# A change to a kernel

A Trainium2 kernel in raw Bass. Each change is traced through the code before it is run; then its result is given, and at the end why.

## The inputs

From the reference program:

~~~python
D_MODEL = 1024
BATCH = 1
SEQ = 512
DEPTH = 2
GRID_W = 64
CTX_LEN = 256
N_EVEN = (DEPTH + 1) // 2
N_ODD = DEPTH // 2
EPS = 1e-6
ROPE_BASE = 10000.0
RET_HEADS = 4
RET_DK = 128
RET_DV = 128
RET_CHUNK = 128
RET_QK = RET_HEADS * RET_DK
RET_VW = RET_HEADS * RET_DV
LRU_WIDTH = 512
LRU_BLOCKS = 8
LRU_BLOCK = LRU_WIDTH // LRU_BLOCKS
LRU_CONV = 4
LRU_C = 8.0
AB_SPLITS = (RET_QK, 2 * RET_QK, 2 * RET_QK + RET_VW, 2 * RET_QK + 2 * RET_VW,
             2 * RET_QK + 2 * RET_VW + LRU_WIDTH)
AB_IN = 2 * RET_QK + 2 * RET_VW + 2 * LRU_WIDTH
AB_MIX = RET_VW + LRU_WIDTH
MLA_HEADS = 16
MLA_NOPE = 64
MLA_ROPE = 32
MLA_V = 64
MLA_Q_RANK = 384
MLA_KV_RANK = 256
MLA_IN = MLA_Q_RANK + MLA_KV_RANK + MLA_ROPE
MLA_Q_BLOCK = 128
MLA_SCALE = (MLA_NOPE + MLA_ROPE) ** -0.5
MOE_GROUPS = 4
MOE_PER_GROUP = 8
MOE_EXPERTS = MOE_GROUPS * MOE_PER_GROUP
MOE_TOPK = 2
MOE_HIDDEN = 512
MOE_BLOCK = 128
kernel_name = 'hybrid_retention_rglru_mla_hmoe_dit'
~~~

The reference program's inputs, by name, type and shape:

~~~text
x: float32 [1, 512, 1024]
c: float32 [1, 1024]
ctx: float32 [1, 256, 1024]
c_ctx: float32 [1024]
ada_w: float32 [2, 1024, 6144]
ada_b: float32 [2, 6144]
norm_g: float32 [2, 2, 1024]
ab_w_in: float32 [1, 1024, 3072]
ab_w_out: float32 [1, 1024, 1024]
ret_decay_logit: float32 [1, 2, 4]
lru_conv_w: float32 [1, 4, 512]
lru_conv_b: float32 [1, 512]
lru_gate_w: float32 [1, 2, 2, 8, 64, 64]
lru_gate_b: float32 [1, 2, 2, 512]
lru_lambda: float32 [1, 2, 512]
mla_w_in: float32 [1, 1024, 672]
mla_q_norm_g: float32 [1, 384]
mla_kv_norm_g: float32 [1, 256]
mla_w_uq: float32 [1, 384, 1536]
mla_w_ukv: float32 [1, 256, 2048]
mla_w_out: float32 [1, 1024, 1024]
moe_group_w: float32 [2, 1024, 4]
moe_group_b: float32 [2, 4]
moe_expert_w: float32 [2, 1024, 32]
moe_expert_b: float32 [2, 32]
moe_w_gate: float32 [2, 32, 1024, 512]
moe_w_up: float32 [2, 32, 1024, 512]
moe_w_down: float32 [2, 32, 512, 1024]
final_norm_g: float32 [1024]
~~~

## The kernel

This version passes the check below. Parts that the changes do not touch are left out, as marked.

~~~python
import math
from contextlib import ExitStack
import numpy as np
import concourse.bass as bass
from concourse import mybir
F32 = mybir.dt.float32
I32 = mybir.dt.int32
ALU = mybir.AluOpType
ACT = mybir.ActivationFunctionType
AX = mybir.AxisListType.X
P = 128
DM = 1024
# ... lines 13 to 16 left out
KD = DM // P
# ... lines 18 to 33 left out
E = G * EPG
HID = 512
HT_N = HID // P
# ... lines 37 to 41 left out
    def __init__(self, eng, sem, base=0):
        self.eng, self.sem, self.n = eng, sem, base
# ... lines 44 to 62 left out
    def sem(self, name):
        self.sems.append(self.nc.alloc_semaphore(f"{self.tag}_{name}"))
        return self.sems[-1]
# ... lines 66 to 89 left out
def carve(space):
    used = [0]
    def piece(_name, shape):
        size = math.prod(shape[1:])
        part = space[:, used[0]:used[0] + size]
        used[0] += size
# ... lines 96 to 101 left out
class RowNorm:
# ... lines 103 to 111 left out
    def square(self, act, t):
        nc, col = self.nc, slice(t, t + 1)
# ... lines 114 to 121 left out
    def inverse(self, dve, link, t):
        col = slice(t, t + 1)
        dve.wait_ge(self.root_done, t + 1)
        refined_rsqrt(self.nc, link, self.rstd[:, col], self.root[:, col], self.ms[:, col], self.tmp[:, col])
class NormRoute(RowNorm):
    def __init__(self, nc, c, a, s, layer, sub, t0, x_half, h_out, h_stored, sb, logits, side, hT, ring):
        super().__init__(nc, c, a, s, t0, lambda eng, t: x_half(eng, 2 * t + 1), sb)
        self.layer, self.sub, self.h_out, self.h_stored, self.hT, self.ring = layer, sub, h_out, h_stored, hT, ring
        self.HB = len(h_stored)
        self.streams = range(1 if t0 else 2)
        S = len(self.streams)
# ... lines 133 to 139 left out
        self.cols = sb("ncols", [P, S, KD])
# ... lines 141 to 148 left out
    def columns(self, t):
        return slice(t % self.ring * P, (t % self.ring + 1) * P)
    def load(self, sp):
        a, layer = self.a, self.layer
        sp.dma_start(self.g[:], a["norm_g"][layer, self.sub:self.sub + 1, :]
                     .to_broadcast([P, DM])).then_inc(self.g_ready, 16)
        for st in self.streams:
            sp.dma_start(self.mb[:, st].rearrange("p r n -> p (r n)"),
                         self.c.mods[st, layer:layer + 1, self.sub * 3 * DM:(self.sub * 3 + 2) * DM]
                         .to_broadcast([P, 2 * DM])).then_inc(self.m_ready, 16)
        for st in self.streams:
            sp.dma_start(self.cols[:, st], self.c.mods[st, layer, self.sub * 3 * DM:(self.sub * 3 + 1) * DM]
                         .rearrange("(p k) -> p k", k=KD)).then_inc(self.cols_ready, 16)
        for part, name in ((slice(0, G), "moe_group"), (slice(G, ROUTES), "moe_expert")):
            n = part.stop - part.start
            sp.dma_start(self.rw[:, :, part], a[name + "_w"][layer].rearrange("(k p) n -> p k n", p=P)).then_inc(self.rw_ready, 16)
            sp.dma_start(self.rows_w[:, :, part], a[name + "_w"][layer].rearrange("(p k) n -> p k n", k=KD)).then_inc(self.cols_ready, 16)
            sp.dma_start(self.rb[:, part], a[name + "_b"][layer:layer + 1, :].to_broadcast([P, n])).then_inc(self.rw_ready, 16)
    def prepare(self, dve, link, eps=True):
        V = self.nc.vector
        S = len(self.streams)
# ... lines 170 to 177 left out
        for st in self.streams:
            product = self.hT[:, :, 0:ROUTES]
            link(V.tensor_tensor(product, self.rows_w[:], self.cols[:, st, :, None].to_broadcast([P, KD, ROUTES]), ALU.mult))
# ... lines 181 to 188 left out
        S = len(self.streams)
# ... lines 190 to 193 left out
    def scale(self, dve, t, half):
        cols = slice(half * 512, (half + 1) * 512)
# ... lines 196 to 199 left out
        self.nc.vector.tensor_tensor(self.h[:, t % self.HB, cols], self.c.X[:, self.t0 + t, cols],
                                     self.mb[:, self.stream(t), 1, cols], ALU.mult).then_inc(self.scaled, 1)
# ... lines 202 to 249 left out
        for half in range(2):
# ... lines 251 to 292 left out
def ab_project(nc, c, a, k, hT, rows, u, yT, space, gw, rest):
    with Scope(nc, "abp") as s:
        S = 2
# ... lines 296 to 310 left out
        R, I = ([RI[:, (2 * n + i) * TOK:(2 * n + i + 1) * TOK] for i in range(2)] for n in range(2))
# ... lines 312 to 326 left out
        ORDER = (2, 1, 4, 5, 3)
# ... lines 328 to 335 left out
        SR = len(sum_ring[0])
# ... lines 337 to 394 left out
        def ada_columns(r):
            l, part = divmod(r, PER)
            return l, slice(part * AC, (part + 1) * AC)
        def bias_rows(buf, st):
            return buf[st:P:32, :]
        def load_bias(eng, r, buf, ready):
            l, cols = ada_columns(r)
            for st in range(2):
                eng.dma_start(bias_rows(buf, st), a["ada_b"][l, cols].rearrange("(j n) -> j n", n=512)).then_inc(ready, 16)
        @block.sync
        def _(sp):
# ... lines 406 to 409 left out
            def ada_chunk(r, kk, buf, ready):
                l, cols = ada_columns(r)
                sp.dma_start(buf, a["ada_w"][l, :, cols].rearrange("(p k) n -> p k n", k=KD)[:, kk, :]).then_inc(ready, 16)
# ... lines 413 to 435 left out
            for dg in range(4):
                for half in range(2):
                    src = a["lru_gate_w"][0, dg // 2, dg % 2].rearrange("(c b) i j -> b i c j", b=2)
                    at = (half + dg % 2) % 2
                    sp.dma_start(gw[half * LB:(half + 1) * LB, dg // 2, :, at * LB:(at + 1) * LB],
                                 src[half]).then_inc(gw_ready, 16)
            sp.wait_ge(z_set, 1)
            cleared_to = 0
            for i in range(len(groups)):
# ... lines 445 to 466 left out
                if i in OUT_AT:
                    n = OUT_AT[i]
                    l, cols = ada_columns(ORDER[n])
                    sp.wait_ge(mod_done, n + 1)
                    for st in range(2):
                        sp.dma_start(c.mods[st, l, cols].rearrange("(j n) -> j n", n=512),
# ... lines 473 to 478 left out
        def _(pool):
# ... lines 480 to 502 left out
            for n, (b, lo) in enumerate((b, lo) for b in range(2) for lo in (0, L2)):
                pool.wait_ge(ev_act, C + (b + 1) * NT)
                xr = rows[:, b, CT + lo:CT + lo + L2, :].rearrange("p t (h two n) -> p t h two n", h=RH, two=2)
# ... lines 506 to 515 left out
        def _(pe):
            def ada_step(kk, buf):
                for j in range(4):
                    last = nc.tensor.matmul(aps[32 * j:32 * j + 32, :], sT[:, kk, :], buf[:, j * 512:(j + 1) * 512],
# ... lines 520 to 557 left out
            for i, (b, what) in enumerate(groups):
# ... lines 559 to 577 left out
                if i - C + 1 in BEFORE:
# ... lines 579 to 584 left out
                    for e, (o, m) in enumerate(PARTS):
                        for half in range(2):
                            ch = slice(half * LB, (half + 1) * LB)
# ... lines 588 to 670 left out
        def _(dve):
# ... lines 672 to 674 left out
            def ada_sum(n):
                r, kk = SUMMED[n // KD], n % KD
                buf = sum_ring[n >= KD][n % SR]
# ... lines 678 to 682 left out
                for st, total in enumerate(sums[r]):
                    s_col = sT[:, kk, st:st + 1]
                    if kk == 0:
                        last = V.tensor_scalar(total, buf, s_col, None, ALU.mult)
                    else:
                        last = V.scalar_tensor_tensor(out=total, in0=buf, scalar=s_col, in1=total, op0=ALU.mult, op1=ALU.add)
# ... lines 689 to 706 left out
            for n, lo in enumerate((0, NT // 2)):
                cols = slice(lo, lo + NT // 2)
                dve.wait_ge(root_done, n + 1)
                refined_rsqrt(nc, link, rstd[:, cols], root[:, cols], ms[:, cols], tmp[:, cols])
# ... lines 711 to 725 left out
            cols = mod_cols.rearrange("p n (j r) -> p r j n", r=32)
            V.tensor_copy(shift[:].rearrange("p s (j n) -> p s j n", j=2), cols[:, 0:2, 0:2, :]).then_inc(mod_ready, 1)
            for st in range(2):
                V.scalar_tensor_tensor(out=scale[:, st].rearrange("p (j n) -> p j n", j=2), in0=cols[:, st, 2:4, :], scalar=1.0,
# ... lines 730 to 800 left out
        s.sem(n) for n in ("ready", "io", "e_in", "e_out", "tchain", "lg_ready", "xi_done", "dm_done", "dcols"))
# ... lines 802 to 865 left out
def retention(nc, c, a, k, rows, qT, kT, w, w_ready, ms):
    ORDER = (list(range(NT)), list(range(CT))[::-1] + list(range(CT, NT))[::-1])
# ... lines 868 to 985 left out
def ab_output(nc, c, a, room, rows, yT, w, w_ready, ms, ew):
    with Scope(nc, "abo") as s:
        rT = rows[:, 2].rearrange("p t n -> p (t n)").rearrange("p (h n) -> p h n", h=RH)
        sg = rows[:, 3]
        used = carve(rows[:, 0:2].rearrange("p a t n -> p (a t n)"))
        tmp = [used(f"tmp{i}", [P, 512]) for i in range(2)]
# ... lines 992 to 1003 left out
        homes = {"njunk": used, "nh": used, "nmb": turned}
# ... lines 1005 to 1016 left out
        def _(sp):
            load_gates(sp, c, gate, gate_ready, 0, 0, 2)
            norm.load(sp)
# ... lines 1020 to 1095 left out
def add_gated(nc, dve, link, c, gate, t, half, t0, ps, tmp, mm, x_done):
    st = 1 if t0 + t < CT else 0
    n = 2 * t + half
    cols = slice(half * 512, (half + 1) * 512)
    dve.wait_ge(mm, n + 1)
    link(nc.vector.tensor_tensor(tmp[n % 2][:], ps[n % len(ps)][:], gate[:, st, cols], ALU.mult))
    nc.vector.tensor_tensor(c.X[:, t0 + t, cols], c.X[:, t0 + t, cols], tmp[n % 2][:], ALU.add).then_inc(x_done, 1)
    dve.wait_ge(x_done, n + 1)
def load_gates(sp, c, gate, ready, layer, sub, streams):
    for st in range(streams):
        sp.dma_start(gate[:, st], c.mods[st, layer:layer + 1, (sub * 3 + 2) * DM:(sub * 3 + 3) * DM]
                     .to_broadcast([P, DM])).then_inc(ready, 16)
PIECE = KD * HID
HOME_ROWS, HOME_W, HOME_Y = 4 * NT * QK, KD * DM, LT * TOK
def ab_layer(nc, c, a, k, home, room):
    with Scope(nc, "ab") as s:
# ... lines 1112 to 1124 left out
        pieces = [home[:, i * PIECE:(i + 1) * PIECE] for i in range(6)]
# ... lines 1126 to 1130 left out
def mla_inputs(nc, c, a, hT, k):
# ... lines 1132 to 1135 left out
    with Scope(nc, "mlain") as s:
# ... lines 1137 to 1164 left out
        def copy_out(eng_copy, eng_scale, i, kind, x, b):
            bank = ps[i % RB]
            if kind == "cq":
                return [eng_copy(p[:, x, :], bank[:, 0:QR])]
            if kind == "v":
                return [eng_copy(k.V[:, x, b * 512:(b + 1) * 512], bank[:])]
            if kind == "q":
                return [eng_copy(q[:, x, b * 512:(b + 1) * 512], bank[:])]
            if kind == "k":
# ... lines 1174 to 1207 left out
        def _(pe):
            wv = wkv[:].rearrange("p k (h two n) -> p k h two n", two=2, n=VD)
            def group(i):
                kind, x, b = groups[i]
# ... lines 1212 to 1214 left out
                if kind == "cq":
# ... lines 1216 to 1218 left out
                elif kind == "v":
# ... lines 1220 to 1222 left out
                elif kind == "q":
# ... lines 1224 to 1226 left out
                elif kind == "k":
# ... lines 1228 to 1285 left out
        def _(dve):
# ... lines 1287 to 1293 left out
            def inverse(n, lo, hi, width):
                cols = slice(lo, hi)
                dve.wait_ge(root_done, n)
                rms_rows(V, link, rstd[:, cols], root[:, cols], ms[:, cols], tmp[:, cols], width)
# ... lines 1298 to 1333 left out
def attention(nc, c, a, k):
# ... lines 1335 to 1342 left out
    with Scope(nc, "att") as s:
# ... lines 1344 to 1429 left out
        def _(dve):
# ... lines 1431 to 1437 left out
            def scale(n):
                i = slice(n % R, n % R + 1)
# ... lines 1440 to 1456 left out
def mla_output(nc, c, a, k, ew):
    L = NT - CT
    with Scope(nc, "mlao") as s:
# ... lines 1460 to 1472 left out
        def _(sp):
            norm.load(sp)
# ... lines 1475 to 1546 left out
def routing(nc, c, layer, t0, r, s, take, take_low, banks):
# ... lines 1548 to 1575 left out
        s.sem(n) for n in ("io_ready", "limit_set", "m_done", "pos_done", "rchain", "hots_done", "list_done", "counted", "listed"))
# ... lines 1577 to 1607 left out
    def vector(dve):
# ... lines 1609 to 1638 left out
            link(V.tensor_reduce(into, chosen.rearrange("p k (t e) -> p (k t) e", e=E), AX, ALU.add))
        of_expert(ioE, expert)
        dve.wait_ge(pos_done, 1)
        of_choice(pps.rearrange("p t e -> p (t e)")[:, None, :].to_broadcast([P, 2, T * E]), pos)
        link(V.tensor_reduce(cnt, cps.rearrange("p t e -> p e t"), AX, ALU.add))
        V.tensor_copy(r.cnt[:], cnt).then_inc(counted, 1)
        link(V.tensor_scalar(raw[:, 2 * T:], cnt, -1.0, 0.0, ALU.add, ALU.max))
        link(V.tensor_copy(whole[:], raw))
        link(V.tensor_scalar(shifted[:], whole[:], CAP.bit_length() - 1, None, ALU.arith_shift_right))
        link(V.tensor_copy(full, shifted[:]))
        link(V.tensor_tensor_scan(ends, onesE, blocks, 0.0, ALU.mult, ALU.add))
        link(V.tensor_tensor(starts, ends, blocks, ALU.subtract))
        link(V.scalar_tensor_tensor(out=starts, in0=starts, scalar=float(E - 1), in1=ioE,
                                    op0=ALU.add, op1=ALU.subtract))
        of_expert(starts, start)
        link(V.scalar_tensor_tensor(out=blk, in0=nb, scalar=0.0, in1=start, op0=ALU.is_gt, op1=ALU.mult))
        link(V.tensor_tensor(blk, blk, expert, ALU.add))
        link(V.tensor_tensor(blk, blk, nb, ALU.add))
        link(V.scalar_tensor_tensor(out=row, in0=nb, scalar=-float(CAP), in1=pos, op0=ALU.mult, op1=ALU.add))
        for k in range(2):
            half = slice(k * T, (k + 1) * T)
            link(V.tensor_tensor(blk_hot[:, half, :], iob[:, None, :].to_broadcast([P, T, NB]),
                                 blk[:, half, None].to_broadcast([P, T, NB]), ALU.is_equal))
            V.tensor_tensor(blk_hot[:, half, :], blk_hot[:, half, :], tokid[:, :, None].to_broadcast([P, T, NB]),
                            ALU.mult).then_inc(hots_done, 1)
            V.tensor_tensor(row_hot[:, half, :], iop[:, None, :].to_broadcast([P, T, P]),
                            row[:, half, None].to_broadcast([P, T, P]), ALU.is_equal).then_inc(hots_done, 1)
        link(V.scalar_tensor_tensor(out=r.slot[:, 0:2 * T], in0=blk, scalar=float(CAP), in1=row,
                                    op0=ALU.mult, op1=ALU.add))
        link(V.tensor_tensor(oute, ends[:, None, :].to_broadcast([P, OVB, E]),
                             iob[:, 0:OVB, None].to_broadcast([P, OVB, E]), ALU.is_le))
        link(V.tensor_reduce(ove[:, 0:OVB], oute, AX, ALU.add))
        link(V.tensor_scalar(ove[:, 0:OVB], ove[:, 0:OVB], float(E - 1), None, ALU.min))
        link(V.tensor_copy(ove[:, OVB:OVB + 1], ends[:, E - 1:E]))
        link(V.tensor_copy(r.more[:, 0:OVB + 1], ove))
        dve.wait_ge(list_done, 1)
        V.tensor_scalar(r.tok[:, 0:NB], lps, float(NONE), limit[:, 0:1], ALU.add, ALU.min).then_inc(listed, 1)
    return Routing(gpsimd, tensor, vector, counted, listed)
SLOTS = 3
class ExpertWeights:
    def __init__(self, nc, a, layer, early, freed=(), late=None, y_space=None):
        self.a, self.layer, self.early, self.freed, self.late, self.y_space = a, layer, early, freed, late, y_space
# ... lines 1681 to 1687 stand in the diff
            self.buf[kind, q] = space.rearrange("p (k n) -> p k n", k=HT_N if kind == "d" else KD)
    def place(self, pieces):
        for kind, q in pieces:
            shape = [P, HT_N, DM] if kind == "d" else [P, KD, HID]
            self.buf[kind, q] = self.scope.sb(f"w{kind}{q}", shape, side="right")
    def place_rest(self):
# ... lines 1694 to 1709 stand in the diff
    def load_freed(self, sp):
        for kind, q, _space in self.freed:
            self.load(sp, kind, q, q)
    def rows_stored(self, eng, tiles):
        for stored in self.h_stored:
            eng.wait_ge(stored, 16 * (tiles // 2))
    def close(self):
        self.scope.__exit__(None, None, None)
class Further:
    def __init__(self, sync, gpsimd, tensor, scalar, vector):
        self.sync, self.gpsimd, self.tensor, self.scalar, self.vector = sync, gpsimd, tensor, scalar, vector
def further_blocks(nc, c, a, layer, t0, r, s, buf, before):
    T = NT - t0
    OVB = T * 2 - 1
    wg, wu, wd, idx, spare, xg, xT, sg, h, hT, y, xps, gps, ups, hps, yps = buf
    w_ready, idx_done, x_ready, xtr, xt, gu, sg_done, h_done, htr, ht, down, y_done, stored = (
        s.sem(n) for n in ("m_w_ready", "m_idx_done", "m_x_ready", "m_xtr", "m_xt", "m_gu", "m_sg_done", "m_h_done",
                           "m_htr", "m_ht", "m_down", "m_y_done", "m_stored"))
    wg_e = a["moe_w_gate"][layer].rearrange("e (k p) n -> e p k n", p=P)
    wu_e = a["moe_w_up"][layer].rearrange("e (k p) n -> e p k n", p=P)
    wd_e = a["moe_w_down"][layer].rearrange("e (k p) n -> e p k n", p=P)
    ys = c.ys.rearrange("(b p) n -> b p n", p=P)
    def asked(eng):
        return eng.value_load(r.more[0:1, OVB:OVB + 1], min_val=0, max_val=OVB)
    def sync(sp):
        num = asked(sp)
        with sp.If(num > 0):
            before.weights(sp)
            with sp.Fori(0, OVB) as b:
                with sp.If(b < num):
                    e = sp.value_load(r.more[0:1, bass.ds(b, 1)], min_val=0, max_val=E - 1)
                    sp.dma_start(wg[:], wg_e[bass.ds(e, 1)].rearrange("o p k n -> (o p) k n")).then_inc(w_ready, 16)
                    sp.dma_start(wu[:], wu_e[bass.ds(e, 1)].rearrange("o p k n -> (o p) k n")).then_inc(w_ready, 16)
                    sp.dma_start(wd[:], wd_e[bass.ds(e, 1)].rearrange("o p k n -> (o p) k n")).then_inc(w_ready, 16)
                    sp.wait_ge(y_done, b + 1)
                    sp.dma_start(ys[bass.ds(b + E, 1)].rearrange("o p n -> (o p) n"), y[:]).then_inc(stored, 16)
    def gpsimd(pool):
        num = asked(pool)
        with pool.If(num > 0):
            before.rows(pool)
            with pool.Fori(0, OVB) as b:
                with pool.If(b < num):
                    nc.gpsimd.tensor_copy(idx[:], r.tok[:, bass.ds(b + E, 1)]).then_inc(idx_done, 1)
                    pool.wait_ge(idx_done, b + 1)
                    nc.gpsimd.tensor_tensor(spare[:], spare[:], spare[:], ALU.add)
                    nc.gpsimd.indirect_dma_start(xg[:], None, c.h_rows[:, :],
                                                 bass.IndirectOffsetOnAxis(idx[:], 0), bounds_check=TOK - 1,
                                                 oob_is_err=False).then_inc(x_ready, 16)
                    pool.wait_ge(stored, b * 16 + 16)
    def tensor(pe):
        num = asked(pe)
        with pe.If(num > 0):
            with pe.Fori(0, OVB) as b:
                with pe.If(b < num):
# ... lines 1764 to 1775 left out
                    for k in range(HT_N):
# ... lines 1777 to 1779 left out
                    for half in range(2):
                        for k in range(HT_N):
                            last = nc.tensor.matmul(yps[half][:], hT[:, k, :],
                                                    wd[:, k, half * 512:(half + 1) * 512],
                                                    start=(k == 0), stop=(k == HT_N - 1))
# ... lines 1785 to 1798 left out
                    dve.wait_ge(xtr, b + 1)
                    nc.vector.tensor_copy(xT[:, 0:4, :], xps[0][:])
                    nc.vector.tensor_copy(xT[:, 4:8, :], xps[1][:]).then_inc(xt, 1)
                    dve.wait_ge(sg_done, b + 1)
                    nc.vector.tensor_tensor(h[:], sg[:], ups[:], ALU.mult).then_inc(h_done, 1)
                    dve.wait_ge(htr, b + 1)
                    nc.vector.tensor_copy(hT[:], hps[:]).then_inc(ht, 1)
                    dve.wait_ge(down, b + 1)
                    nc.vector.tensor_copy(y[:, 0:512], yps[0][:])
                    nc.vector.tensor_copy(y[:, 512:1024], yps[1][:]).then_inc(y_done, 1)
    return Further(sync, gpsimd, tensor, scalar, vector)
class Before:
    def __init__(self, weights, rows, stores):
        self.weights, self.rows, self.stores = weights, rows, stores
def experts(nc, c, a, layer, t0, r, w):
    with Scope(nc, f"exp{layer}") as s:
        S = len(w.g)
        LOOPS = (E - 1) // S
        H, Q = P // 2, P // 4
        HC = HID // 2
        idx = [s.sb(f"idx{i}", [P, 1], I32) for i in range(S)]
        y_space = s.sb("y", [P, S * DM]) if w.y_space is None else w.y_space
        y = [y_space[:, i * DM:(i + 1) * DM] for i in range(S)]
        spare = s.sb("spare", [1, 1])
        space = c.hT[:].rearrange("p k n -> p (k n)")
        xg = [space[:, i * DM:(i + 1) * DM] for i in range(S)]
        take = carve(space[:, S * DM:])
        xT = take("xT", [P, KD, P])
        sg = take("sg", [P, HID])
        h = take("h", [P, HID])
        hT = take("hT", [P, HT_N, P])
        x_by = [x.rearrange("r (p k) -> r k p", k=KD) for x in xg]
        h_by = h.rearrange("r (k p two) -> r k two p", p=P, two=2)
        xps = [s.ps(f"xps{i}", [P, 4, P]) for i in range(2)]
        gps, ups = s.ps("gps", [P, HID]), s.ps("ups", [P, HID])
        hps = s.ps("hps", [P, HT_N, P])
        yps = [s.ps(f"yps{i}", [P, 512]) for i in range(2)]
        route = routing(nc, c, layer, t0, r, s, carve(space[:, S * DM:]), carve(y_space[:]),
                        (gps, ups, hps[:].rearrange("p k n -> p (k n)"), yps[1][:]))
        x_ready = [s.sem(f"x_ready{i}") for i in range(S)]
        y_free = [s.sem(f"y_free{i}") for i in range(S)]
        (g_used, u_used, d_used, idx_done, xg_set, xg_free, xt_act, xt_dve, xtr, sg_done, h_done, htr, ht_done,
         y_act, y_dve) = (s.sem(n) for n in (
# ... lines 1842 to 1849 stand in the diff
        def all_stored(dve):
            dve.wait_ge(y_free[0], 16 * (len(range(0, E, S)) + 1))
        more = further_blocks(nc, c, a, layer, t0, r, s,
                              (w.g[0], w.u[0], w.d[0], idx[0], spare, xg[0], xT, sg, h, hT, y[0], xps, gps, ups, hps, yps),
                              Before(all_used, all_turned, all_stored))
        block = s.block()
        ys = c.ys.rearrange("(b p) n -> b p n", p=P)
        def turns(eng, turn):
            with eng.Fori(0, LOOPS) as i:
                for q in range(S):
                    turn(i * S + q, q, i)
            for n in range(LOOPS * S, E):
                turn(n, n % S, n // S)
        def rows_of(eng, n):
            return eng.value_load(r.cnt[0:1, bass.ds(n, 1)], min_val=0, max_val=TOK)
        def by_rows(eng, n, work):
            sized(eng, rows_of(eng, n), work)
        def staggered(eng, first, turn, last):
            rows = rows_of(eng, 0)
            first(rows)
            with eng.Fori(0, LOOPS) as i:
                before = rows_of(eng, i * S)
                for q in range(1, S + 1):
                    n = i * S + q
                    rows = rows_of(eng, n)
                    turn(n, q % S, i + q // S, (q - 1) % S, i + (q - 1) // S, rows, before)
                    before = rows
            before = rows_of(eng, LOOPS * S)
            for n in range(LOOPS * S + 1, E):
                rows = rows_of(eng, n)
                turn(n, n % S, n // S, (n - 1) % S, (n - 1) // S, rows, before, follow=n + 1 < E)
                before = rows
            last(E - 1, (E - 1) % S, (E - 1) // S, before)
        def sized(eng, rows, work):
            with eng.If(rows > H):
                work(P)
            with eng.Else():
                with eng.If(rows > Q):
                    work(H)
                with eng.Else():
                    work(Q)
        @block.sync
        def _(sp):
            if w.late:
                w.rows_stored(sp, NT - t0)
                w.load(sp, *w.late[0:2], S - 1)
            else:
                for kind, q in w.rest[:-1]:
                    w.load(sp, kind, q, q)
# ... lines 1899 to 1908 stand in the diff
            gate_up(0, 0)
            AHEAD = (E - S - 1) // S
            with sp.Fori(0, AHEAD) as i:
                for q in range(S):
                    gate_up(i * S + (q + 1), (q + 1) % S)
                    down(i * S + q, q)
            for n in range(AHEAD * S, E - S):
                if n + 1 < E - S:
                    gate_up(n + 1, (n + 1) % S)
                down(n, n % S)
            more.sync(sp)
        @block.gpsimd
        def _(pool):
            route.gpsimd(pool)
            nc.gpsimd.memset(spare[:], 0.0)
            for x in xg:
                nc.gpsimd.memset(x, 0.0).then_inc(xg_set, 1)
            pool.wait_ge(xg_set, S)
            w.rows_stored(pool, NT - t0)
            pool.wait_ge(route.counted, 1)
            def gather(n, q, index, listed=False):
                def work(rows):
                    if listed:
                        pool.wait_ge(route.listed, 1)
                    nc.gpsimd.indirect_dma_start(xg[q][0:rows, :], None, c.h_rows[:, :],
                                                 bass.IndirectOffsetOnAxis(index[0:rows], 0), bounds_check=TOK - 1,
                                                 oob_is_err=False).then_inc(x_ready[q], 16)
                by_rows(pool, n, work)
            def turn(n, q):
                pool.wait_ge(xg_free, n + 1)
                nc.gpsimd.tensor_copy(idx[q][:], r.tok[:, bass.ds(n + S, 1)]).then_inc(idx_done, 1)
                pool.wait_ge(idx_done, n + 1)
                nc.gpsimd.tensor_tensor(spare[:], spare[:], spare[:], ALU.add)
                gather(n + S, q, idx[q])
            for n in range(S):
                gather(n, n, r.tok[:, n:n + 1], listed=True)
            ROUNDS = (E - S) // S
            with pool.Fori(0, ROUNDS) as i:
                for q in range(S):
                    turn(i * S + q, q)
            for n in range(ROUNDS * S, E - S):
                turn(n, n % S)
            more.gpsimd(pool)
        @block.tensor
        def _(pe):
            route.tensor(pe)
            pe.wait_ge(route.listed, 1)
            def x_transposes(n, q, i):
                pe.wait_ge(x_ready[q], i * 16 + 16)
                pe.wait_ge(xt_act, n + 1)
                pe.wait_ge(xt_dve, n + 1)
                for k in range(KD):
                    last = nc.tensor.transpose(xps[k // 4][:, k % 4, :], x_by[q][:, k, :], c.ident[:])
# ... lines 1962 to 1968 stand in the diff
                def work(rows):
                    at = 0 if rows == P else H
                    if rows == Q:
                        for k in range(KD):
                            for j in range(2):
                                last_g = nc.tensor.matmul(gps[j * Q:(j + 1) * Q, 0:HC], x[:, k, 0:Q],
                                                          w.g[q][:, k, j * HC:(j + 1) * HC],
                                                          start=(k == 0), stop=(k == KD - 1))
                            for j in range(2):
# ... lines 1978 to 1999 stand in the diff
                pe.wait_ge(ht_done, n + 1)
                def work(rows):
                    at = 0 if rows == P else H
                    if rows == Q:
                        for k in range(2):
                            last = nc.tensor.transpose(hps[:, k, 0:H], h_by[H:P, 0, k, :], c.ident[H:P, H:P])
                    else:
                        for k in range(HT_N):
                            last = nc.tensor.transpose(hps[:, k, 0:rows], h_by[at:at + rows, k // 2, k % 2, :],
                                                       c.ident[at:at + rows, at:at + rows])
# ... lines 2010 to 2016 stand in the diff
                def work(rows):
# ... lines 2018 to 2023 stand in the diff
                                                        start=(k == 0), stop=(k == HT_N - 1))
# ... lines 2025 to 2030 stand in the diff
                                                start=(k == 0), stop=(k == HT_N - 1))
                    last.then_inc(d_used, 1)
                sized(pe, rows, work)
            def first(rows):
                up(0, 0, 0, rows)
                x_transposes(1, 1, 0)
                h_transposes(0, rows)
            def turn(n, q, i, qb, ib, rows, before, follow=True):
                up(n, q, i, rows)
                if follow:
                    x_transposes(n + 1, (q + 1) % S, i + (q + 1) // S)
                down(n - 1, qb, ib, before)
                h_transposes(n, rows)
            x_transposes(0, 0, 0)
            staggered(pe, first, turn, down)
            more.tensor(pe)
        @block.scalar
        def _(act):
            act.wait_ge(route.listed, 1)
            act.sem_inc(xt_act, 1)
            act.sem_inc(y_act, 1)
            for free in y_free:
                act.sem_inc(free, 16)
            def x_copy(n, q):
                act.wait_ge(xtr, n + 1)
                nc.scalar.copy(xT[:, 0:4, :], xps[0][:]).then_inc(xt_act, 1)
# ... lines 2057 to 2063 stand in the diff
                        return
                    nc.scalar.activation(sg[at:at + rows, :], gps[0:rows, :], ACT.Silu).then_inc(sg_done, 1)
                sized(act, rows, work)
            def rows_out(n, q, i, count):
                def store(rows):
                    act.wait_ge(y_act, n + 2)
                    act.wait_ge(y_dve, n + 2)
                    act.dma_start(ys[bass.ds(n, 1), 0:rows].rearrange("o p n -> (o p) n"), y[q][0:rows, :]).then_inc(y_free[q], 16)
                def work(rows):
                    act.wait_ge(d_used, n + 1)
                    act.wait_ge(y_free[q], i * 16 + 16)
                    if rows == Q:
                        nc.scalar.copy(y[q][0:Q, 0:HC], yps[0][0:Q, 0:HC])
                        nc.scalar.copy(y[q][0:Q, HC:2 * HC], yps[0][Q:2 * Q, 0:HC]).then_inc(y_act, 1)
                    else:
                        nc.scalar.copy(y[q][0:rows, 0:512], yps[0][0:rows, :]).then_inc(y_act, 1)
                    fewer = {P: H + Q, H: Q + Q // 2, Q: Q // 2}[rows]
                    with act.If(count > fewer):
                        store(rows)
                    with act.Else():
                        store(fewer)
                sized(act, count, work)
            def first(rows):
                silu(0, rows)
                x_copy(1, 1)
            def turn(n, q, i, qb, ib, rows, before, follow=True):
                silu(n, rows)
                if follow:
                    x_copy(n + 1, (q + 1) % S)
                rows_out(n - 1, qb, ib, before)
            x_copy(0, 0)
            staggered(act, first, turn, rows_out)
            more.scalar(act)
            for q in range(S):
                act.wait_ge(y_free[q], 16 * (len(range(q, E, S)) + 1))
        @block.vector
        def _(dve):
            route.vector(dve)
            dve.wait_ge(route.listed, 1)
            dve.sem_inc(xt_dve, 1)
            dve.sem_inc(h_done, 1)
            dve.sem_inc(ht_done, 1)
            dve.sem_inc(y_dve, 1)
            def x_copy(n, q):
                dve.wait_ge(xtr, n + 1)
                dve.sem_inc(xg_free, 1)
                nc.vector.tensor_copy(xT[:, 4:8, :], xps[1][:]).then_inc(xt_dve, 1)
# ... lines 2111 to 2117 stand in the diff
                        return
                    nc.vector.tensor_tensor(h[at:at + rows, :], sg[at:at + rows, :], ups[at:at + rows, :],
                                            ALU.mult).then_inc(h_done, 1)
                sized(dve, rows, work)
            def turned(n, rows):
                def work(rows):
                    dve.wait_ge(htr, n + 1)
                    if rows == Q:
                        nc.vector.tensor_copy(hT.rearrange("p (a b) r -> p b a r", b=2)[:, :, :, 0:Q],
                                              hps[:, 0:2, 0:H].rearrange("p b (a r) -> p b a r", a=2)).then_inc(ht_done, 1)
                    else:
                        nc.vector.tensor_copy(hT[:, :, 0:rows], hps[:, :, 0:rows]).then_inc(ht_done, 1)
                sized(dve, rows, work)
            def rows_out(n, q, i, rows):
                def work(rows):
                    at = 0 if rows == P else H
                    dve.wait_ge(d_used, n + 1)
                    dve.wait_ge(y_free[q], i * 16 + 16)
                    if rows == Q:
                        nc.vector.tensor_copy(y[q][0:Q, 2 * HC:3 * HC], yps[1][H:H + Q, 0:HC])
                        nc.vector.tensor_copy(y[q][0:Q, 3 * HC:4 * HC], yps[1][H + Q:P, 0:HC]).then_inc(y_dve, 1)
                        return
                    nc.vector.tensor_copy(y[q][0:rows, 512:1024], yps[1][at:at + rows, :]).then_inc(y_dve, 1)
                sized(dve, rows, work)
            def first(rows):
                hidden(0, rows)
                x_copy(1, 1)
                turned(0, rows)
            def turn(n, q, i, qb, ib, rows, before, follow=True):
                hidden(n, rows)
                if follow:
                    x_copy(n + 1, (q + 1) % S)
                rows_out(n - 1, qb, ib, before)
                turned(n, rows)
            x_copy(0, 0)
            staggered(dve, first, turn, rows_out)
            more.vector(dve)
def combine(nc, c, a, layer, t0, r, prefetch=None):
    T = NT - t0
    with Scope(nc, f"comb{layer}") as s:
        YB = 3
        y = [[s.sb(f"y{b}{k}", [P, DM]) for k in range(2)] for b in range(YB)]
        got = [s.sem(f"got{b}") for b in range(YB)]
# ... lines 2161 to 2169 left out
        def _(sp):
            load_gates(sp, c, gate, gate_ready, layer, 1, 1 if t0 else 2)
            sp.wait_ge(got[0], 32)
            norm.load(sp)
# ... lines 2174 to 2177 left out
        def _(pool):
            for t in range(T + 1):
                if t < T:
                    if t >= YB:
                        pool.wait_ge(x_done, t - YB + 1)
                    for k in range(2):
                        nc.gpsimd.indirect_dma_start(y[t % YB][k][:], None, c.ys[:, :],
                                                     bass.IndirectOffsetOnAxis(r.slot[:, k * T + t:k * T + t + 1], 0)
# ... lines 2186 to 2232 left out
def combine_into_mla(nc, c, a, r, m):
    T = NT
    layer = 0
    with Scope(nc, f"comb{layer}") as s:
# ... lines 2237 to 2243 left out
        cols = s.sb("cols", [P, 5, KD])
# ... lines 2245 to 2255 left out
        def _(sp):
# ... lines 2257 to 2260 left out
            load_gates(sp, c, gate, gate_ready, layer, 1, 2)
# ... lines 2262 to 2264 left out
        def _(pool):
            link = Chain(pool, pchain)
            def turned(t):
                col = slice(t, t + 1)
# ... lines 2269 to 2278 left out
            for t in range(T):
                if t >= YB:
                    pool.wait_ge(x_done, t - YB + 1)
                for k in range(2):
                    nc.gpsimd.indirect_dma_start(y[t % YB][k][:], None, c.ys[:, :],
                                                 bass.IndirectOffsetOnAxis(r.slot[:, k * T + t:k * T + t + 1], 0)
# ... lines 2285 to 2290 left out
        def _(act):
# ... lines 2292 to 2297 left out
            def evict(t):
                st = 1 if t < CT else 0
                act.wait_ge(tr, 2 * t + 1)
                for kk in range(4):
                    last = nc.scalar.activation(c.hT[:, kk, t * P:(t + 1) * P], tp[2 * (t % 2)][:, kk, :], ACT.Identity,
                                                scale=cols[:, 2 * st + 1, kk:kk + 1], bias=cols[:, 2 * st, kk:kk + 1])
# ... lines 2304 to 2326 left out
        def _(dve):
# ... lines 2328 to 2330 left out
            def inverse(t):
                col = slice(t, t + 1)
                dve.wait_ge(norm.root_done, t + 1)
                V.reciprocal(norm.rstd[:, col], norm.root[:, col]).then_inc(inverted, 1)
            def evict(t):
                st = 1 if t < CT else 0
                dve.wait_ge(tr, 2 * t + 2)
                for kk in range(4, KD):
                    last = V.tensor_scalar(c.hT[:, kk, t * P:(t + 1) * P], tp[2 * (t % 2) + 1][:, kk - 4, :],
                                           cols[:, 2 * st + 1, kk:kk + 1], cols[:, 2 * st, kk:kk + 1], ALU.mult, ALU.add)
# ... lines 2341 to 2347 left out
            link(V.tensor_copy(cols[:], cps[:]))
            for st in range(2):
                V.scalar_tensor_tensor(out=cols[:, 2 * st + 1, :], in0=cols[:, 2 * st + 1, :], scalar=1.0, in1=cols[:, 4, :],
# ... lines 2351 to 2407 left out
def moe_rows(nc, c, a, layer, t0, r, w):
    w.place_rest()
    experts(nc, c, a, layer, t0, r, w)
# ... lines 2411 to 2413 left out
class FinalNorm(RowNorm):
# ... lines 2415 to 2418 left out
    def load(self, sp):
        sp.dma_start(self.g[:], self.a["final_norm_g"].rearrange("(o n) -> o n", o=1)
                     .to_broadcast([P, DM])).then_inc(self.g_ready, 16)
# ... lines 2422 to 2439 left out
def backbone(nc, a, out):
    c = Box()
    c.out = out
    c.mods = nc.dram_tensor("mods", (2, DEPTH, 6 * DM), F32, kind="Internal").ap()
    c.h_rows = nc.dram_tensor("h_rows", (TOK, DM), F32, kind="Internal").ap()
    slots = (E + 2 * NT - 1) * P
    c.ys = nc.dram_tensor("ys", (slots, DM), F32, kind="Internal").ap()
    with Scope(nc, "all") as s:
# ... lines 2448 to 2450 left out
        c.ident, c.ones, c.before = (s.sb(n, [P, P]) for n in ("ident", "ones", "before"))
# ... lines 2452 to 2454 left out
        with Scope(nc, "home") as s0:
            home = s0.sb("pieces", [P, 6 * PIECE])[:]
            room = s0.sb("room", [P, SLOTS * DM])[:]
            with Scope(nc, "tables") as s1:
                k = Box()
                k.sp = s1.sb("sp", [P, 2 * RH + 2 * LT])
# ... lines 2461 to 2474 left out
_INS = ['x', 'c', 'ctx', 'c_ctx', 'ada_w', 'ada_b', 'norm_g', 'ab_w_in', 'ab_w_out', 'ret_decay_logit',
        'lru_conv_w', 'lru_conv_b', 'lru_gate_w', 'lru_gate_b', 'lru_lambda', 'mla_w_in', 'mla_q_norm_g',
        'mla_kv_norm_g', 'mla_w_uq', 'mla_w_ukv', 'mla_w_out', 'moe_group_w', 'moe_group_b', 'moe_expert_w',
        'moe_expert_b', 'moe_w_gate', 'moe_w_up', 'moe_w_down', 'final_norm_g']
# ... lines 2479 to 2491 left out
def kernel(**inputs):
# ... lines 2493 to 2496 left out
    for name in _INS:
        v = np.ascontiguousarray(inputs[name])
        arrays[f"in_{name}"] = v
        args[name] = nc.dram_tensor(f"in_{name}", v.shape, mybir.dt.from_np(v.dtype), kind="ExternalInput").ap()
    for name, v in rope_tables().items():
        arrays[f"in_{name}"] = v
        args[name] = nc.dram_tensor(f"in_{name}", v.shape, F32, kind="ExternalInput").ap()
    out = nc.dram_tensor("out", (1, SEQ, DM), F32, kind="ExternalOutput").ap()
    backbone(nc, args, out)
    return run(nc, [arrays], core_ids=[0]).results[0]["out"]
~~~

## The check

Each version is built for the chip and then run in the instruction-level simulator with its race detector on. The run must end, and the outputs must be finite and agree with the reference within bounds. A version can fail by a data race, a semaphore race, a deadlock, NaN or inf, wrong values, a read of memory that it has not written, or a refusal by the build. The simulator fills memory that was never written with NaN and refuses most reads of bytes that still belong to an earlier tile.

## Change 1, to the kernel above

~~~diff
--- before.py
+++ after.py
@@ -1681,7 +1681,7 @@
         self.scope = Scope(nc, f"moew{layer}").__enter__()
         self.buf = {}
         self.gu_ready = [self.scope.sem(f"gu_ready{i}") for i in range(SLOTS)]
-        self.d_ready = [self.scope.sem(f"d_ready{i}") for i in range(SLOTS)]
+        self.d_ready = [[self.scope.sem(f"d_ready{half}{i}") for i in range(SLOTS)] for half in range(2)]
         self.h_stored = [self.scope.sem(f"h_stored{i}") for i in range(2)]
         self.place(early)
         for kind, q, space in (*freed, *([late] if late else [])):
@@ -1694,16 +1694,20 @@
         self.rest = [(kind, q) for q in range(SLOTS) for kind in "gud" if (kind, q) not in self.buf]
         self.place(self.rest)
         self.g, self.u, self.d = ([self.buf[kind, q] for q in range(SLOTS)] for kind in "gud")
-    def load(self, sp, kind, e, q):
+    def load_half(self, sp, kind, e, q, half):
         if kind == "d":
-            src = self.a["moe_w_down"][self.layer].rearrange("e (k p two) n -> e p k (two n)", p=P, two=2)[bass.ds(e, 1)]
-            sp.dma_start(self.buf[kind, q][:].rearrange("p (k two) n -> p k (two n)", two=2),
-                         src.rearrange("o p k n -> (o p) k n")).then_inc(self.d_ready[q], 16)
+            src = self.a["moe_w_down"][self.layer].rearrange("e (k p two) n -> e p k (two n)", p=P, two=2)[bass.ds(e, 1), :, half:half + 1]
+            sp.dma_start(self.buf[kind, q][:].rearrange("p (k two) n -> p k (two n)", two=2)[:, half:half + 1],
+                         src.rearrange("o p k n -> (o p) k n")).then_inc(self.d_ready[half][q], 16)
             return
         name = "moe_w_gate" if kind == "g" else "moe_w_up"
-        src = self.a[name][self.layer].rearrange("e (p k) n -> e p (k n)", p=P)[bass.ds(e, 1)]
-        sp.dma_start(self.buf[kind, q][:].rearrange("p k n -> p (k n)"),
+        cols = slice(half * PIECE // 2, (half + 1) * PIECE // 2)
+        src = self.a[name][self.layer].rearrange("e (p k) n -> e p (k n)", p=P)[bass.ds(e, 1), :, cols]
+        sp.dma_start(self.buf[kind, q][:].rearrange("p k n -> p (k n)")[:, cols],
                      src.rearrange("o p m -> (o p) m")).then_inc(self.gu_ready[q], 16)
+    def load(self, sp, kind, e, q):
+        for half in range(2):
+            self.load_half(sp, kind, e, q, half)
     def load_early(self, sp):
         for kind, q in self.early:
             self.load(sp, kind, q, q)
@@ -1842,8 +1846,8 @@
              "g_used", "u_used", "d_used", "idx_done", "xg_set", "xg_free", "xt_act", "xt_dve", "xtr", "sg_done",
              "h_done", "htr", "ht_done", "y_act", "y_dve"))
         def all_used(sp):
-            sp.wait_ge(g_used, E)
-            sp.wait_ge(u_used, E)
+            sp.wait_ge(g_used, 2 * E)
+            sp.wait_ge(u_used, 2 * E)
             sp.wait_ge(d_used, E)
         def all_turned(pool):
             pool.wait_ge(xtr, E)
@@ -1899,10 +1903,10 @@
                 sp.wait_ge(x_ready[0], 16)
                 w.load(sp, *w.rest[-1], S - 1)
             def gate_up(n, q):
-                sp.wait_ge(g_used, n + 1)
-                w.load(sp, "g", n + S, q)
-                sp.wait_ge(u_used, n + 1)
-                w.load(sp, "u", n + S, q)
+                for kind, used in (("g", g_used), ("u", u_used)):
+                    for half in range(2):
+                        sp.wait_ge(used, n * 2 + half + 1)
+                        w.load_half(sp, kind, n + S, q, half)
             def down(n, q):
                 sp.wait_ge(d_used, n + 1)
                 w.load(sp, "d", n + S, q)
@@ -1962,7 +1966,7 @@
                 last.then_inc(xtr, 1)
             def up(n, q, i, rows):
                 x = xT
-                pe.wait_ge(w.gu_ready[q], i * 32 + 32)
+                pe.wait_ge(w.gu_ready[q], i * 64 + 64)
                 pe.wait_ge(xt_act, n + 2)
                 pe.wait_ge(xt_dve, n + 2)
                 pe.wait_ge(h_done, n + 1)
@@ -1978,22 +1982,25 @@
                                 last_u = nc.tensor.matmul(ups[H + j * Q:H + (j + 1) * Q, 0:HC], x[:, k, 0:Q],
                                                           w.u[q][:, k, j * HC:(j + 1) * HC],
                                                           start=(k == 0), stop=(k == KD - 1))
-                        last_g.then_inc(g_used, 1)
-                        last_u.then_inc(u_used, 1)
+                            if k % (KD // 2) == KD // 2 - 1:
+                                last_g.then_inc(g_used, 1)
+                                last_u.then_inc(u_used, 1)
                         return
                     if rows == P:
                         for bank, wt, used in ((gps, w.g[q], g_used), (ups, w.u[q], u_used)):
                             for k in range(KD):
                                 last = nc.tensor.matmul(bank[:], x[:, k, :], wt[:, k, :], start=(k == 0), stop=(k == KD - 1))
-                            last.then_inc(used, 1)
+                                if k % (KD // 2) == KD // 2 - 1:
+                                    last.then_inc(used, 1)
                         return
                     for k in range(KD):
                         last_g = nc.tensor.matmul(gps[0:rows, :], x[:, k, 0:rows], w.g[q][:, k, :],
                                                   start=(k == 0), stop=(k == KD - 1))
                         last_u = nc.tensor.matmul(ups[at:at + rows, :], x[:, k, 0:rows], w.u[q][:, k, :],
                                                   start=(k == 0), stop=(k == KD - 1))
-                    last_g.then_inc(g_used, 1)
-                    last_u.then_inc(u_used, 1)
+                        if k % (KD // 2) == KD // 2 - 1:
+                            last_g.then_inc(g_used, 1)
+                            last_u.then_inc(u_used, 1)
                 sized(pe, rows, work)
             def h_transposes(n, rows):
                 pe.wait_ge(h_done, n + 2)
@@ -2010,7 +2017,7 @@
                     last.then_inc(htr, 1)
                 sized(pe, rows, work)
             def down(n, q, i, rows):
-                pe.wait_ge(w.d_ready[q], i * 16 + 16)
+                pe.wait_ge(w.d_ready[0][q], i * 16 + 16)
                 pe.wait_ge(ht_done, n + 2)
                 pe.wait_ge(y_act, n + 1)
                 pe.wait_ge(y_dve, n + 1)
@@ -2018,6 +2025,8 @@
                     at = 0 if rows == P else H
                     if rows == Q:
                         for k in range(HT_N):
+                            if k == HT_N // 2:
+                                pe.wait_ge(w.d_ready[1][q], i * 16 + 16)
                             for j in range(4):
                                 last = nc.tensor.matmul(yps[j // 2][j * Q:(j + 1) * Q, 0:HC], hT[:, k, 0:Q],
                                                         w.d[q][:, k, j * HC:(j + 1) * HC],
@@ -2025,6 +2034,8 @@
                         last.then_inc(d_used, 1)
                         return
                     for k in range(HT_N):
+                        if k == HT_N // 2:
+                            pe.wait_ge(w.d_ready[1][q], i * 16 + 16)
                         nc.tensor.matmul(yps[0][0:rows, :], hT[:, k, 0:rows], w.d[q][:, k, 0:512],
                                          start=(k == 0), stop=(k == HT_N - 1))
                         last = nc.tensor.matmul(yps[1][at:at + rows, :], hT[:, k, 0:rows], w.d[q][:, k, 512:1024],
@@ -2057,7 +2068,7 @@
             def silu(n, rows):
                 def work(rows):
                     at = 0 if rows == P else H
-                    act.wait_ge(g_used, n + 1)
+                    act.wait_ge(g_used, n * 2 + 2)
                     act.wait_ge(h_done, n + 1)
                     if rows == Q:
                         nc.scalar.activation(sg[H:P, 0:HC], gps[0:H, 0:HC], ACT.Silu).then_inc(sg_done, 1)
@@ -2111,7 +2122,7 @@
             def hidden(n, rows):
                 def work(rows):
                     at = 0 if rows == P else H
-                    dve.wait_ge(u_used, n + 1)
+                    dve.wait_ge(u_used, n * 2 + 2)
                     dve.wait_ge(sg_done, n + 1)
                     if rows == Q:
                         nc.vector.tensor_tensor(h[H:P, 0:HC], sg[H:P, 0:HC], ups[H:P, 0:HC], ALU.mult).then_inc(h_done, 1)
~~~

### Trace

1. The hunks in diff order:
 - `d_ready` becomes a 2 x 3 table of semaphores, `d_ready{half}{i}`.
 - `load` becomes two calls of `load_half`. Gate and up weights split by columns of `PIECE`, and down weights by the middle index `k`. The buffers are `buf[kind, q]`, and the semaphores are `gu_ready[q]` and `d_ready[half][q]`.
 - `all_used` waits for `2 * E` on `g_used` and `u_used`.
 - `gate_up` on the sync queue waits and loads per half.
 - `up` waits for `i * 64 + 64`, and its three branches increment `g_used` and `u_used` twice per expert.
 - `down` waits for `d_ready[0][q]` at its head and for `d_ready[1][q]` at `k == HT_N // 2`, in both branches.
 - `silu` and `hidden` wait for `n * 2 + 2`.

2. Shapes of the gate and up halves. `KD` = 8 and `HID` = 512, so `PIECE` = 4096 elements. `cols` is 0:2048 or 2048:4096, which are `k` = 0..3 and `k` = 4..7 of `[P, KD, HID]`. The source is `"e (p k) n -> e p (k n)"`: row step 4096, and the slice leaves 2048 contiguous elements on 128 partitions. The destination has the same `[128, 2048]`. Merging `(o p)` meets an `o` of size 1 whose step is 524288 = 128 * 4096, so it stays mergeable. The two halves together cover every byte that `up` reads.

3. Shapes of the down halves. `HT_N` = 4 and `HID` = 512 = k * 128 * 2, so `k` has size 2. The source `[bass.ds(e, 1), :, half:half + 1]` is `[1, 128, 1, 2048]` and after the rearrange `[128, 1, 2048]`. The destination `"p (k two) n -> p k (two n)"` sliced the same way is also `[128, 1, 2048]`. Half 0 is weight index 0, 1 and half 1 is 2, 3. `HT_N // 2` = 2, so the second wait stands just before the first matmul that reads index 2. The `(o p)` merge has `o` of size 1 with step 524288 against 128 * 2048; the size-1 dim carries no step, and slicing `k` does not alter that relation.

4. Do all first loads count right? `load_early`, `load_freed`, `w.late` and `w.rest` go through `load`, which runs both halves. A slot's gate and up loads add 4 * 16 = 64 to `gu_ready[q]`; `up` with i = 0 waits for 64. Each down load adds 16 to each `d_ready[half][q]`; `down` waits for 16 on each. Callers of `load_early` are in lines left out, but the method's signature is unchanged.

5. Can a partial count meet `gu_ready[q]` early? The Trainium skill's DMA page warns that two DMAs in flight on one semaphore can fill each other's count. Here the wait asks for the sum of all four of a round. For slot 0, round 0 needs 64. Round 1 (expert 3) issues its first load after `g_used` >= 1, and that increment comes from a matmul issued after the tensor queue passed the wait for 64. So no round 1 increment can stand in for a round 0 one. A middle round, i = 5, expert 15: the wait is 384 = 6 * 64, and the 64 of round 6 begin after `g_used` >= 31, from expert 15's own matmuls. The last, expert 30, i = 10, waits for 704. The same argument runs through `d_used` for `d_ready`: `d_used` follows both waits of the expert.

6. Does a half overwrite weights still being read? For expert n, `gate_up` waits `n * 2 + 1` then `n * 2 + 2`. In the P branch the gate loop increments at `k` = 3 and 7, then the up loop likewise. In the H branch and the Q branch both increment at the same two trips. In the Q branch `last_g` is the `j` = 1 matmul of that `k`, and the `j` = 0 one is before it. The Trainium skill's TensorE page states that matmuls start and end in program order, so the increment at `k` = 3 covers all reads of 0..3. Expert 0 gives counts 1 and 2, expert 14 gives 29 and 30, and expert 31 gives 63 and 64. The DMA behind count 2n + 1 writes only columns 0:2048 while `k` = 4..7 is still read: disjoint bytes.

7. Might the Q branch miss an increment, since it returns early? The `if k % (KD // 2) ...` stands inside `for k`, before `return`; `last_g` and `last_u` are both set in that trip. Two of each, as in the other branches.

8. Could ScalarE read `gps` at the half count? `silu` waits `n * 2 + 2`, the second gate increment, at `k` = 7. `hidden` waits the same on `u_used`. Expert 0 waits for 2, expert 31 for 64. In the P branch `up` goes on writing `ups` while `silu` reads `gps`: separate tiles. In the H and Q branches the last up matmul may still write `ups` during `silu`, also another tile. The next `up` waits `h_done` >= n + 1, which follows both readers, as its unchanged line shows.

9. Is the second down wait reached everywhere? The Q branch has it ahead of the `j` loop at `k` = 2; the other branch, shared by H and P, has it too. A semaphore wait inside an open accumulation group only delays the tensor queue; no other matmul enters between, so the group's written bits are untouched.

10. Deadlock? The sync queue runs `gate_up(0)`, then `gate_up(1)`, `down(0)` and so on. `up(n)` needs all four loads before its first matmul and then needs no new load, so both counts reach 2n + 2. `down(n - 1)` needs both halves, loaded S experts before or at the start. With E = 32 and S = 3, `AHEAD` = 9 covers `gate_up` to 27 and `down` to 26; the tail gives `gate_up(28)`, `down(27)`, `down(28)`. Nothing waits on a later entry of its own queue.

11. Register expressions: `n * 2 + half + 1` has n = `i * S + c`, a product over a sum. `x_transposes` already forms `i * 16 + 16` with i = `i + (q + 1) // S`, which is such a product.

12. Ending and resources. `all_used` waits 64, 64 and `d_used` 32, the final counts, before `w.g[0]`, `w.u[0]` and `w.d[0]` are overwritten. Three more semaphores per `ExpertWeights`, with distinct names, and no new memory. The total count of semaphores cannot be formed, but three are few beside the 256 on the core, of which some are reserved.

13. Weighing: the riskiest new access is the DMA into the first half of gate weights while the second half is still read; the increment at `k % 4 == 3` and `sp.wait_ge(used, n * 2 + half + 1)` close it. Every wait on the changed counters in the printed lines was rescaled. The forecast is that the version passes; what remains open is a user of `d_ready` in unprinted lines.

Verdict before the run: it passes the check (chance of passing: 90 in 100).

### Result

The version passed the check. It also gave the right result on a Trainium2 chip.

## Why change 1 passed

A near version failed with a semaphore race:

~~~text
SemaphoreRace: PE (I-3786) waits for semaphore $105 moew0_d_ready0 >= 48, which can be met by SP (I-2998) (incremented it to 48) and also by SP (I-3003) (incremented it to 64): on hardware the wait may pass after either.
~~~

From that version to this one:

~~~diff
--- before.py
+++ after.py
@@ -1682,5 +1682,5 @@
         self.buf = {}
         self.gu_ready = [self.scope.sem(f"gu_ready{i}") for i in range(SLOTS)]
-        self.d_ready = [self.scope.sem(f"d_ready{i}") for i in range(SLOTS)]
+        self.d_ready = [[self.scope.sem(f"d_ready{half}{i}") for i in range(SLOTS)] for half in range(2)]
         self.h_stored = [self.scope.sem(f"h_stored{i}") for i in range(2)]
         self.place(early)
@@ -1699,5 +1699,5 @@
             src = self.a["moe_w_down"][self.layer].rearrange("e (k p two) n -> e p k (two n)", p=P, two=2)[bass.ds(e, 1), :, half:half + 1]
             sp.dma_start(self.buf[kind, q][:].rearrange("p (k two) n -> p k (two n)", two=2)[:, half:half + 1],
-                         src.rearrange("o p k n -> (o p) k n")).then_inc(self.d_ready[q], 16)
+                         src.rearrange("o p k n -> (o p) k n")).then_inc(self.d_ready[half][q], 16)
             return
         name = "moe_w_gate" if kind == "g" else "moe_w_up"
@@ -2018,5 +2018,5 @@
                 sized(pe, rows, work)
             def down(n, q, i, rows):
-                pe.wait_ge(w.d_ready[q], i * 32 + 16)
+                pe.wait_ge(w.d_ready[0][q], i * 16 + 16)
                 pe.wait_ge(ht_done, n + 2)
                 pe.wait_ge(y_act, n + 1)
@@ -2027,5 +2027,5 @@
                         for k in range(HT_N):
                             if k == HT_N // 2:
-                                pe.wait_ge(w.d_ready[q], i * 32 + 32)
+                                pe.wait_ge(w.d_ready[1][q], i * 16 + 16)
                             for j in range(4):
                                 last = nc.tensor.matmul(yps[j // 2][j * Q:(j + 1) * Q, 0:HC], hT[:, k, 0:Q],
@@ -2036,5 +2036,5 @@
                     for k in range(HT_N):
                         if k == HT_N // 2:
-                            pe.wait_ge(w.d_ready[q], i * 32 + 32)
+                            pe.wait_ge(w.d_ready[1][q], i * 16 + 16)
                         nc.tensor.matmul(yps[0][0:rows, :], hT[:, k, 0:rows], w.d[q][:, k, 0:512],
                                          start=(k == 0), stop=(k == HT_N - 1))
~~~

The weakest place is the split wait in `down`. `load` issues both halves of an expert's down weights back to back on the sync queue, with no wait between, and the tensor queue now starts on half 0 alone. The line that keeps this right is `.then_inc(self.d_ready[half][q], 16)`. With i = 1, `pe.wait_ge(w.d_ready[0][q], i * 16 + 16)` asks for 32, and only half 0's two loads have added to that semaphore. Round 2 cannot add to it, since its load first waits on `d_used`, which the round 1 matmuls raise after both waits.

The near version put both halves on `d_ready[q]` and waited for `i * 32 + 16`. For slot 0 and i = 1 that is 48, the wait on `moew0_d_ready0` in the message: I-2998 brings it to 48 and I-3003 to 64. These are likely the two halves of one load. The Trainium skill's DMA page gives the deciding rule: up to 16 engines each add their own share, so two DMAs in flight on one semaphore can fill each other's count, and the wait can pass with half 0 incomplete.

`gu_ready[q]` may stay shared because `up` waits for `i * 64 + 64`, the total of all four loads, and round i + 1 starts only after `g_used` rises.

The trace in hindsight. The forecast was right. Steps 4 and 5 together decided it: step 4 gives each half its own count of 16 per load, and step 5 cites the shared-semaphore warning and orders rounds through `d_used`. Step 5 works that warning out only for `gu_ready`; it does not say that a mid-round wait on one shared `d_ready[q]` would be the danger.

The numbers 384, 704, 31, 64 and `AHEAD` = 9 recount correctly.

Step 4 touched unprinted callers of `load_early`, and the last step left open an unprinted user of `d_ready`. The pass settles both for the checked run, and also shows that the build accepts the sliced sources and the three added semaphores per `ExpertWeights`.

To carry over. When one load is split into DMAs that the consumer waits for separately, check that each separately awaited part has its own semaphore, or that the increments a wait does not count are ordered after that wait or after the increments it counts. A shared one is sound where the wait asks for the total of all the parts and the next round's loads are held back until that wait has passed or until the increments it counts have been made.
